# A change to a kernel

A Trainium2 kernel in Tile. Each change is traced through the code before it is run; then its result is given, and at the end why.

## The inputs

From the reference program:

~~~python
D_MODEL = 1024
BATCH = 1
SEQ = 1024
DEPTH = 1
N_MIXERS = 2
EPS = 1e-6
GDN_QK_HEADS = 8
GDN_V_HEADS = 16
GDN_HEAD_DIM = 128
GDN_CONV = 4
GDN_CHUNK = 64
GDN_QK_W = GDN_QK_HEADS * GDN_HEAD_DIM
GDN_V_W = GDN_V_HEADS * GDN_HEAD_DIM
GDN_CONV_W = 2 * GDN_QK_W + GDN_V_W
GDN_IN = GDN_CONV_W + GDN_V_W + 2 * GDN_V_HEADS
NSA_HEADS = 16
NSA_GROUPS = 4
NSA_HPG = NSA_HEADS // NSA_GROUPS
NSA_HEAD_DIM = 64
NSA_CMP_LEN = 32
NSA_CMP_STRIDE = 16
NSA_SLC_LEN = 64
NSA_TOP_K = 8
NSA_WINDOW = 512
NSA_QBLOCK = 128
NSA_Q_W = NSA_HEADS * NSA_HEAD_DIM
NSA_KV_W = NSA_GROUPS * NSA_HEAD_DIM
NSA_IN = 2 * NSA_Q_W + 6 * NSA_KV_W + 3 * NSA_HEADS
REL_BUCKETS = 32
REL_MAX_DIST = 128
NEG_INF = -1e30
N_HEADS_A = 4
HEAD_DIM_A = 64
W_A = N_HEADS_A * 2 * HEAD_DIM_A
N_HEADS_B = 4
HEAD_DIM_B = D_MODEL // 8
W_B = N_HEADS_B * HEAD_DIM_B
CONV_W = 4
Q_BLOCK = 128
MLSTM_CHUNK = 64
N_IN = 4 * W_A + 5 * W_B + 2 * N_HEADS_B + 2 * D_MODEL
_drawn_inputs = setup_inputs
def setup_inputs(seed=0):
    out = dict(first_inputs(seed))
    for name, value in second_inputs(seed + 1).items():
        if name != "x":
            out[name + "_2"] = value
    return out
def setup_inputs(seed=0):
    import zlib
    import numpy as np
    out = dict(_drawn_inputs(seed))
    spreads = {}
    factors = {'ada_b': 3.06}
    for name, (base, spread) in spreads.items():
        noise = np.random.default_rng([zlib.crc32(name.encode()), seed]).standard_normal(out[name].shape)
        drawn = base * np.exp(spread * noise) if base else spread * noise
        out[name] = jnp.asarray(drawn.astype(out[name].dtype))
    for name, factor in factors.items():
        out[name] = (out[name] * factor).astype(out[name].dtype)
    return out
~~~

## The kernel

This version passes the check below. Parts that the changes do not touch are left out, as marked.

~~~python
from collections import deque
from contextlib import ExitStack
import concourse.bass as bass
import concourse.tile as tile
from concourse import mybir
F32 = mybir.dt.float32
F32R = mybir.dt.float32r
AF = mybir.ActivationFunctionType
OP = mybir.AluOpType
PSUM = bass.MemoryType.PSUM
DRAM = bass.MemoryType.DRAM
T = 1024
D = 1024
# ... lines 14 to 16 left out
KD = D // 128
NCH = T // 128
def ap_of(a, offset, dims):
    return bass.AP(tensor=a.tensor, offset=a.offset + offset, ap=dims)
class Job:
    def __init__(self):
        self.done = self.ready = False
        self.out = None
class Pace:
# ... lines 26 to 29 left out
        self.slots, self.seen, self.count = {}, {}, {}
# ... lines 31 to 50 left out
    def ready(self, eng, boxes, write):
# ... lines 52 to 86 left out
    def cost(self, eng, op, outs, ins, args):
        n = 1
        for _, c in outs[0].ap[1:]:
# ... lines 90 to 106 left out
        if eng == "scalar":
            f = args.get("func", None)
# ... lines 109 to 117 left out
    def plan(self, eng, args, kw):
# ... lines 119 to 121 left out
        if kw.get("accum_out") is not None:
            outs.append(kw["accum_out"])
            ins = [a for a in ins if a is not outs[1]]
        box = lambda x: [b for b in map(self.box, x) if b]
        bo, bi = box(outs), box(ins)
        psum = box([a for a in ins if bass.MemoryType.PSUM in str(a.space)])
        return outs, ins, bo, bi, max(self.ready(eng, bo + psum, True), self.ready(eng, bi, False))
    def issue(self, eng, op, args, kw, plan):
        outs, ins, bo, bi, ready = plan
        start = max(self.t[eng], ready)
        if op == "dma_start":
            n = 4
            for _, c in outs[0].ap:
# ... lines 135 to 138 left out
        else:
# ... lines 140 to 144 left out
            if shared:
                self.port[eng].append((start, end))
        src = "dma" if op == "dma_start" else eng
        self.note(src, bo, end, True)
        self.note(src, bi, end, False)
        return start, end
class Engine:
    def __init__(self, net, name, eng):
        self.net, self.name, self.eng = net, name, eng
    def __getattr__(self, op):
        f = getattr(self.eng, op)
        def run(*args, **kw):
            net, pace = self.net, self.net.pace
            plan = pace.plan(None if self.name == "sync" else self.name, args, kw)
            if net.auto:
                start = max(plan[-1], pace.t[self.name]) if BUSY else plan[-1]
                slack = SLACK[self.name] + (net.es if self.name != "tensor" else 0)
                while start > pace.t["tensor"] + slack and net.fill():
# ... lines 163 to 187 left out
class Work:
    def __init__(self, net, slack):
        self.q, self.net, self.slack = deque(), net, slack
    def extend(self, items):
        for f, eng, *cond in items:
# ... lines 193 to 195 left out
            self.q.append((f, eng, *cond, *[None] * (2 - len(cond))))
    def due(self, force):
        f, eng, after, stage = self.q[0]
        if stage and stage not in self.net.past:
# ... lines 200 to 206 left out
        ap = after and after()
        return ap is None or pace.there(ap) <= (max(t, pace.t[eng]) if self is self.net.hot else t)
    def run(self, force=False):
        n = 0
        while self.q and self.due(force):
# ... lines 212 to 216 left out
    def flush(self):
        while self.q:
            self.q.popleft()[0]()
class Net:
    def __init__(self, ctx, tc, ins, out):
# ... lines 222 to 227 left out
        self.hp = pool(name="acts", bufs=16)
        self.wp = pool(name="weights", bufs=3)
        self.dp = pool(name="scratch", bufs=1, space=DRAM)
        self.pp = pool(name="pproj", bufs=2, space=PSUM)
        self.gp = pool(name="psmall", bufs=2, space=PSUM)
        self.gs = pool(name="pscan", bufs=2, space=PSUM)
        self.queue = deque()
        self.cur = self.parked = None
        self.hot, self.cold, self.side, self.lazy = (Work(self, x) for x in SLK)
# ... lines 237 to 242 stand in the diff
    def ps(self, name="g"):
        return self.gp.tile([128, 512], F32, name=name, tag="g")
    def pss(self, name):
        return self.gs.tile([128, 512], F32, name=name, tag="s")
    def act_slot(self, name):
        return self.hp.tile([128, 1024], F32R, name=name, tag="H")
    def big(self, tag):
        return self.sp.tile([128, 1024], F32, name=tag, tag=tag, bufs=2)
    def const(self, shape, name, dt=F32):
        return self.cp.tile(shape, dt, name=name)
    def split_lo(self, lo, full, hi, eng=None):
        if eng is None:
            t = self.pace.t
            eng = self.nc.gpsimd if t["gpsimd"] + self.pen < max(t["vector"], t["tensor"]) else self.nc.vector
        eng.tensor_tensor(lo, full, hi.bitcast(F32), OP.subtract)
    def step(self):
# ... lines 259 to 263 left out
        for job in (self.parked, self.cur):
            if job is None:
                continue
            try:
                if (next(job.gen) == "blocked" and job is self.cur and self.parked is None and self.queue
                        and ("scan", 0) not in self.past):
# ... lines 270 to 284 left out
    def defer(self):
        auto, self.auto = self.auto, False
        n = sum(w.run() for w in self.order)
# ... lines 288 to 295 left out
    def pump(self, main):
        for n in main:
            if not self.auto:
                for _ in range(n or 0):
                    self.step()
    def wait(self, job):
        n = self.n
        while not job.ready:
# ... lines 304 to 306 left out
    def drain(self, work):
        while work.q:
            self.step()
        return ()
    def need(self, job):
        while not job.done:
            self.step()
        if not job.ready:
            self.hot.flush()
    def wspec(self, w, row0, col0, m, n, stride):
        spec = dict(w=w, row0=row0, col0=col0, m=m, n=n, stride=stride, idx=len(self.wseq), ahead=2)
# ... lines 318 to 324 stand in the diff
            s["raw"] = raw[:, :n * m].rearrange("p (k c) -> p k c", c=m)
# ... lines 326 to 332 stand in the diff
            if s["m"] == 32:
                s["pair"] = t[:, :64 * s["n"]].rearrange("p (k x c) -> p k x c", x=2, c=32)
                self.nc.scalar.copy(s["pair"][:, :, 0], s["raw"])
                return
# ... lines 337 to 343 stand in the diff
                s["lo"] = s["pair"][:, :, 1]
                self.split_lo(s["lo"], s["raw"], s["pair"][:, :, 0])
                return
            s["lo"] = self.wp.tile([128, 512], F32R, name="wlo", tag="wlo")[:, :s["n"] * s["m"]]
            self.split_lo(s["lo"], s["raw"].rearrange("p k c -> p (k c)"), s["hi"])
    def wget(self, spec):
        i = spec["idx"]
        self.wlo(i)
        n = spec["ahead"]
        for d in range(n):
            self.whi(i + d + 1)
        for d in range(n, n + 2):
            self.wload(i + d + 1)
        if "pair" in spec:
            return [spec["pair"][:, k].rearrange("p x c -> p (x c)") for k in range(spec["n"])]
        v = [spec[x].rearrange("p (k c) -> p k c", c=spec["m"]) for x in ("hi", "lo")]
        return [(v[0][:, k], v[1][:, k]) for k in range(spec["n"])]
    def wnext(self, spec):
        for d in range(spec["ahead"]):
            self.wlo(spec["idx"] + d + 1)
    def mm3(self, out, wt, mv, start, stop):
        nc = self.nc
        nc.tensor.matmul(out, wt[0], mv[0], start=start, stop=False)
        nc.tensor.matmul(out, wt[0], mv[1], start=False, stop=False)
        nc.tensor.matmul(out, wt[1], mv[0], start=False, stop=stop)
    def product(self, w, col0, m, stride, acts, evac, halves=(0, 1), hook=None, after=None,
                pairs=None):
        job = Job()
        nk = w.shape[-2] // 128
        specs = [self.wspec(w, q * 128, col0, m, min(4, nk - q), stride) for q in range(0, nk, 4)]
        def gen():
            a = acts()
            yield from self.hold(job)
            ps = self.pp.tile([128, 1024], F32, name="proj", tag="pp")
            order = pairs or [(k, h) for k in range(nk) for h in halves]
            for n, (k, h) in enumerate(order):
                s = specs[k // 4]
                if "wt" not in s:
                    s["wt"] = self.wget(s)
                while len(a) <= k or a[k][h] is None or not self.there(a[k][h][1], False):
                    yield "later"
                self.mm3(ps[:m, h * 512:h * 512 + 512], s["wt"][k % 4], a[k][h], k == 0, k == nk - 1)
                if k % 4 == 0 and h == halves[-1]:
                    self.wnext(s)
                if n + 1 < len(order):
                    yield
                if hook and h == halves[-1]:
                    hook(k)
            while after and after not in self.past:
                yield "blocked"
            self.evacuate(evac(ps, job), ps, job)
        job.gen = gen()
        return job
    def hold(self, job):
        while len(self.held) > 1 and not self.held[0].ready:
            yield
        self.held = [*self.held[-1:], job]
    def narrow(self, w, col0, stride, acts, evac, pairs, psum=None, weights=None):
        job = Job()
        specs = [] if weights else [self.wspec(w, q * 128, col0, 32, 4, stride) for q in (0, 4)]
        def gen():
            a = acts()
            if psum:
                ps = psum()
            else:
                yield from self.hold(job)
                p = self.pp.tile([128, 1024], F32, name="proj", tag="pp")
                ps = [p[:, :512], p[:, 512:]]
            for k, h in pairs:
# ... lines 413 to 416 left out
                while len(a) <= k or a[k][h] is None or not self.there(a[k][h][1], False):
                    yield "later"
                for v in range(2):
                    self.nc.tensor.matmul(ps[h][:64], wt, a[k][h][v], start=k == 0 and v == 0, stop=k == KD - 1 and v == 1)
# ... lines 421 to 424 left out
            self.evacuate(evac(ps, job), ps[1], job)
        job.gen = gen()
        return job
    def evacuate(self, items, ps, job):
        self.hot.extend((*x, lambda: ps) for x in items)
        self.hot.extend([(lambda: setattr(job, "ready", True), 0)])
    def together(self, *jobs):
        todo = list(jobs)
        while todo:
            for j in tuple(todo):
                try:
                    r = next(j.gen)
# ... lines 437 to 444 left out
    def consts(self):
# ... lines 446 to 448 left out
        def rows(key, *parts):
            t = self.sp.tile([128, 128], F32, name=key, tag="softplus", bufs=3)
            n = 0
            for name, ap in parts:
                m = ap.shape[0]
                nc.sync.dma_start(t[n:n + m, :], ap)
                self.col[name] = (key, n, m)
                n += m
            self.rows[key] = t, n
        def late():
# ... lines 459 to 461 left out
            nc.sync.dma_start(self.prm[:, 0], ap_of(i["gdn_dt_bias"], 0, [[0, 128], [1, HV]]))
            nc.sync.dma_start(self.prm[:, 1], ap_of(i["gdn_a_log"], 0, [[0, 128], [1, HV]]))
# ... lines 464 to 481 left out
        self.cond = self.const([128, KD], "cond")
        nc.scalar.activation(self.cond, self.ones[:, :KD], AF.Silu)
# ... lines 484 to 496 left out
    def columns(self, *keys):
        for key in keys:
            src, m = self.rows[key]
# ... lines 500 to 502 left out
    def p(self, name, k=None):
        key, n, m = self.col[name]
# ... lines 505 to 512 left out
    def modulated(self):
        nc, i = self.nc, self.i
        tiles = {}
# ... lines 516 to 580 left out
        def hidden(k, half):
            if half == 0:
                self.hid_t[k] = self.act_slot("hid_hi"), self.act_slot("hid_lo")
            hi, lo = self.hid_t[k]
# ... lines 585 to 594 left out
        pair = self.sp.tile([128, KD, 2, 32], F32R, name="ba_w", tag="Vl", bufs=1)
# ... lines 596 to 615 left out
        w, sums = {}, {}
# ... lines 617 to 623 left out
        def product(ct, k0):
            if k0 == 0:
                sums[ct] = self.sp.tile([128, 128], F32, name="adga", tag="adgs", bufs=4)
            for k in range(4):
                c = cond[:, k0 + k:k0 + k + 1]
                if k0 + k:
                    nc.vector.scalar_tensor_tensor(sums[ct], w[0][:, k], c, sums[ct], op0=OP.mult, op1=OP.add)
                else:
                    nc.vector.tensor_scalar(sums[ct], w[0][:, k], c, None, op0=OP.mult)
            self.lent = False
        def add(c0):
            p = self.ps()
            for q in range(4):
                nc.tensor.matmul(p[:, q:q + 1], sums[c0 + q], self.ones[:, 0:1], start=True, stop=True)
            m = slice(16 + c0, 20 + c0)
            nc.vector.tensor_tensor(self.mod[:, m], p[:, :4], self.p("ada_b")[:, m], OP.add)
        def item(f, *a):
            return lambda: f(*a)
        for ct in range(KD):
# ... lines 643 to 744 left out
    def chan(self, col0, ct, alloc, after, pairs=None):
        def evac(ps, job):
            job.out = alloc()
            return self.conv_items(job.out, ps, lambda t: self.convw[:, t * 32 + ct:t * 32 + ct + 1])
        return self.product(self.i["gdn_w_in"], col0, 128, 6176, lambda: self.hid, evac,
                            after=after if after[1] >= 0 else None, pairs=pairs)
# ... lines 751 to 758 left out
    def job_z(self, h, pairs=None):
        j = h // 2
        def evac(ps, job):
            job.out = self.big("z") if j % 2 == 0 else self.sp.tile([128, 1024], F32, name="z", tag="v", bufs=4)
            return [(lambda: self.nc.scalar.activation(job.out, ps, AF.Silu), 0.6)]
        def hook(k):
# ... lines 765 to 767 left out
        return self.product(self.i["gdn_w_in"], 4096 + h * 128, 128, 6176, lambda: self.hid, evac, hook=hook,
                            after=(("v", j - 1) if j % 2 else ("finish", j - 2)) if j else None, pairs=pairs)
    def decay_rows(self, gt):
        nc = self.nc
        gdram = self.dp.tile([128, 128], F32, name="gdram")
        nc.sync.dma_start(gdram, gt)
        raw = self.sp.tile([128, 512], F32, name="graw", tag="ktok", bufs=2)
# ... lines 775 to 796 left out
            def f():
                p = self.ps("gb")
                nc.tensor.matmul(p, self.gsel[:, q, h:h + 1].to_broadcast([128, 128]), self.grow, start=True, stop=True)
                for n in range(4):
                    s = self.gc[:, 4 * q + n, h:h + 1]
                    nc.vector.scalar_tensor_tensor(e[:, 4 * q + n], p[:, n * 128:(n + 1) * 128], s, self.past0,
                                                   op0=OP.subtract, op1=OP.min)
# ... lines 804 to 809 left out
    def prep_k(self, j, job):
        nc, sp = self.nc, self.sp
# ... lines 812 to 822 left out
        def evac(q, p):
# ... lines 824 to 852 left out
    def prep_v(self, j, jobs):
        nc, sp, S = self.nc, self.sp, self.G[j]
        v = S["v"] = [sp.tile([128, 4, 256], F32, name="v", tag="v", bufs=4) for _ in range(2)]
        for a in range(2):
            yield from self.wait(jobs[a])
            def evac(q, p):
# ... lines 859 to 861 left out
    def prep_q(self, j, job):
        nc, sp, S = self.nc, self.sp, self.G[j]
# ... lines 864 to 867 left out
        def evac(q, p):
# ... lines 869 to 881 left out
    def blocks(self, j):
        nc, sp = self.nc, self.sp
# ... lines 884 to 888 left out
        half = slice(0, 64), slice(64, 128)
# ... lines 890 to 902 left out
            def f():
                nc.vector.tensor_tensor(t, Vl[:, 0:n, r:r + 1].to_broadcast([128, n, m]),
                                        Ul[:, r:r + 1, r + 1:].to_broadcast([128, n, m]), OP.mult)
                nc.vector.tensor_tensor(Vl[:, 0:n, r + 1:], Vl[:, 0:n, r + 1:], t, OP.subtract)
# ... lines 907 to 913 left out
        def get():
            for b, c0 in ((0, 0), (2, 0), (1, 32)):
                nc.sync.dma_start(self.VT[32 * b:32 * b + 32, :, c0:c0 + 32],
                                  vtd[16 * b:16 * b + 16].rearrange("u s c -> s u c"))
            for b in (1, 3, 0, 2):
                s = slice(32 * b, 32 * b + 32)
                nc.sync.dma_start(self.V[s, :, s], vd[16 * b:16 * b + 16].rearrange("u s c -> s u c"))
# ... lines 921 to 923 left out
    def levels(self, j):
        nc, sp, S = self.nc, self.sp, self.G[j]
# ... lines 926 to 930 left out
        half = [(slice(64 * q, 64 * q + 32), slice(64 * q + 32, 64 * q + 64)) for q in range(2)]
# ... lines 932 to 949 left out
        lo, hi = slice(0, 64), slice(64, 128)
# ... lines 951 to 970 left out
        nc, sp, S = self.nc, self.sp, self.G[j]
# ... lines 972 to 1033 left out
        nc, sp, S = self.nc, self.sp, self.G[j]
# ... lines 1035 to 1070 left out
    def work(self, name):
        return self.tc.tile_pool(name=name, bufs=2, reuse_waits="tile")
# ... lines 1073 to 1087 left out
        for n, ahead in enumerate(AH):
            self.wseq[n].update(idx=n, ahead=ahead)
        both = Job()
        both.gen = self.together(ba, K[0], Z[0][0])
# ... lines 1092 to 1123 left out
        self.order = [self.hot, self.cold, self.side, self.lazy]
# ... lines 1125 to 1154 left out
    def oload(self, r, h, bufs=5):
# ... lines 1156 to 1179 left out
    def out_jobs(self):
# ... lines 1181 to 1186 left out
        ps = {}
# ... lines 1188 to 1191 left out
        def evac(r, g, c):
            gate = self.gate[:, g * 512:(g + 1) * 512]
# ... lines 1194 to 1206 left out
        def product(r, g, h, cs, start, end, last=None):
            w = [spec[r, g, h][x] for x in ("hi", "lo")]
            while not self.osplit_there(r, h):
                yield "later"
            for c in cs:
                while start and not self.there(ps[r, g][c]):
                    yield "later"
                m = slice(c * 128, c * 128 + 128)
                self.mm3(ps[r, g][c], [o[:, m] for o in self.osp[r, h]], w, start, end is not None)
                if end and c % 2:
                    end(r, g, c)
                if last and c == cs[-1]:
                    last()
                yield
        def rounds(r, g, hs, ahead, start=True, end=evac):
            part = lambda h, cs, last=None: product(r, g, h, cs, start and h == hs[0], end if h == hs[-1] else None, last)
            for h in hs:
# ... lines 1224 to 1230 left out
                if h in (hs[0], hs[-2]):
                    t = spec[r, g, h + 1]
                    yield from part(h, (0, 1), lambda: self.wnext(s))
                    ahead(h)
                    self.wlo(t["idx"])
                    yield from part(h + 1, (0, 1))
                    ahead(h + 1)
# ... lines 1238 to 1241 left out
                else:
                    yield from part(h, (0, 1), lambda: self.wnext(s))
                    ahead(h)
# ... lines 1245 to 1259 left out
        def gen_a():
            while not all(j.ready for j in self.held):
# ... lines 1262 to 1267 left out
        def part_load(h):
            self.osplit(1, h - HV + 2)
            if len(self.part) < 2:
                t = self.sp.tile([128, 1024], F32, name="part", tag="h2", bufs=4)
                self.nc.sync.dma_start(t, self.pdram[len(self.part)])
                self.part.append(t)
# ... lines 1274 to 1279 left out
        def gen_c():
# ... lines 1281 to 1284 left out
            self.past.add("out")
            for k in self.unsplit_h():
                self.h2split(k)
        self.out_a, self.out_b, self.out_c = Job(), Job(), Job()
        self.out_a.gen, self.out_b.gen, self.out_c.gen = gen_a(), gen_b(), gen_c()
    def unsplit_h(self):
        return [k for k in self.hv if self.h2[k][0] is None]
    def h2split(self, k):
        v = self.hv[k]
        t = self.act_slot("h2hl")
        self.nc.scalar.copy(t[:, :512], v)
        self.split_lo(t[:, 512:], v, t[:, :512])
        self.h2[k][0] = t[:, :512], t[:, 512:]
    def out_phase(self):
        sp = self.sp
        self.hot.slack, self.es = OHS, OES
        self.pen = OPEN
        self.gate = self.bcast(self.gated, 1024, "gateb", sp, bufs=1)
        self.xdram = [self.dp.tile([128, 1024], F32, name=f"xdram{t}") for t in range(NCH)]
        self.h2 = [[None, None] for _ in range(KD)]
# ... lines 1305 to 1313 left out
    def norm_tokens(self, r):
        nc, sp = self.nc, self.sp
        x = []
        def load():
            if len(x) < 4:
                x.append(sp.tile([128, 1024], F32, name="x1", tag="x1", bufs=4))
# ... lines 1320 to 1322 left out
        for n, g in enumerate((0, 1) if r else (1, 0)):
            s = slice(g * 512, (g + 1) * 512)
            for q in range(4):
                while (r, g, q) not in self.yT:
# ... lines 1327 to 1347 left out
        for q in range(4):
            h.append(sp.tile([128, 1024], F32, name="h2", tag="h2", bufs=4))
# ... lines 1350 to 1354 left out
        for k in range(KD):
            p = self.pss("ht") if k % 2 else self.ps()
# ... lines 1357 to 1359 left out
            if r:
                t = self.act_slot("h2hl")
                nc.scalar.activation(t[:, :512], p, AF.Copy, scale=w)
                nc.vector.scalar_tensor_tensor(t[:, 512:], p, w, t[:, :512].bitcast(F32), op0=OP.mult, op1=OP.subtract)
                self.h2[k][1] = t[:, :512], t[:, 512:]
            else:
                self.hv[k] = sp.tile([128, 512], F32, name="hv", tag="hv", bufs=8)
                nc.vector.tensor_scalar(self.hv[k], p, w, None, op0=OP.mult)
                if "out" in self.past:
                    self.h2split(k)
            if k % 2:
                q = k // 2
# ... lines 1372 to 1379 stand in the diff
        for q in range(2):
            p = self.ps()
            for n in range(4):
                self.nc.tensor.transpose(p[:, n * 128:(n + 1) * 128],
                                         xT[:, (4 * q + n) * 128:(4 * q + n + 1) * 128], self.ident)
            evac(q, p)
            yield fill
    def qk_tiles(self, kind, h):
        def tile_(n):
# ... lines 1389 to 1392 left out
    def qk_items(self, kind, t, ps, s):
        nc = self.nc
        rows = slice(0, 64), slice(64, 128)
        def high(c, d):
            return lambda: nc.scalar.copy(t[c][d, s], ps[rows[c], s]), "scalar"
        def low(c, dst, d):
            return lambda: nc.vector.tensor_tensor(dst[d, s], ps[rows[c], s], t[c][rows[c], s].bitcast(F32),
                                                   OP.subtract), "vector"
# ... lines 1401 to 1404 left out
    def block2_jobs(self):
        nc, i = self.nc, self.i
        def plain(col0, tag, bufs, kind, m=128, after=None):
            def evac(ps, job):
                job.out = self.t4(tag, tag, bufs)
                dst, src = job.out[:m], ps[:m]
                if kind == "dve":
                    return [(lambda: nc.vector.tensor_copy(dst, src), 1.2)]
                return [(lambda: nc.scalar.activation(dst, src, kind), 0.5)]
            return self.pin(col0, evac, m, after=after)
        def first(col0, half, kind, store):
            def evac(ps, job):
                s = slice(512 * half, 512 * half + 512)
                if half == 0:
                    store[col0] = (self.qk_tiles(kind, 0) if kind in "qk" else
                                   self.mp.tile([128, 1024], F32, name="first", tag="M"))
                job.out = store[col0]
# ... lines 1422 to 1425 left out
            return self.pin(col0, evac, halves=(half,))
        def qk(col0, kind, h):
            def evac(ps, job):
                job.out = self.qk_tiles(kind, h)
                return self.qk_items(kind, job.out, ps, slice(0, 1024))
            return self.pin(col0, evac)
        def convd(col0, name, c, h):
            def evac(ps, job):
                job.out = self.t4(name, "qk", 6) if h else self.mp.tile([128, 1024], F32, name=name, tag="N", bufs=6)
                return self.conv_items(job.out, ps, lambda t: self.p("conv_qk", t * 8 + c))
            return self.pin(col0, evac)
# ... lines 1437 to 1439 left out
        def sums(ps, job):
            job.out = self.t4("prob", "prob", 4)[:8]
            def add(q, h):
                d, p = job.out[:, 512 * h:512 * h + 512], ps[h][32 * q:32 * q + 8]
                if q:
                    return lambda: nc.vector.tensor_tensor(d, p, d, OP.add), "vector"
                return lambda: nc.scalar.copy(d, p), "scalar"
            return [add(q, h) for q in range(2) for h in range(2)]
        self.igfg = self.narrow(i["w_in_2"], 4608, 6664, lambda: self.h2, sums, [(k, h) for k in range(KD) for h in range(2)])
        self.pre.append([first(c, 1, k, store) for c, k in kinds])
        self.ajobs = [self.pre[1]]
        for h in range(1, 4):
            o = h * 128
            self.ajobs.append([qk(o, "q", h), qk(512 + o, "k", h),
                               plain(1024 + o, "xT", 2, AF.Copy), plain(1536 + o, "zT", 2, AF.Silu)])
        self.mjobs = []
        for h in range(4):
            o = h * 128
            self.mjobs.append([convd(2560 + o, "kT", 4 + h, h), plain(3072 + o, "xT", 2, AF.Copy, after=("mv", h - 1) if h else None),
                               convd(2048 + o, "qT", h, h), plain(3584 + o, "xT", 2, AF.Sigmoid, after=("mo", h - 1)),
# ... lines 1460 to 1494 stand in the diff
        nc = self.nc
        def hi():
            self.macts[k] = (self.act_slot("mhi"), self.act_slot("mlo"))
            nc.scalar.copy(self.macts[k][0], self.merged[k])
        def lo():
            h, l = self.macts[k]
            for c, eng in ((0, nc.vector), (1, nc.gpsimd)):
                s = slice(512 * c, 512 * c + 512)
                self.split_lo(l[:, s], self.merged[k][:, s], h[:, s], eng)
        return [(hi, 0.5), (lo, 0.7)]
    def att_consts(self):
# ... lines 1506 to 1514 left out
        nc.sync.dma_start(lq.rearrange("p a d -> p (a d)"), ap_of(i["lambda_qk_2"], 0, [[0, 128], [1, 256]]))
# ... lines 1516 to 1522 left out
        nc.vector.tensor_scalar(self.nlam, e[:, 1:2], lam_init, None, op0=OP.subtract)
        nc.vector.tensor_tensor(self.nlam, self.nlam, e[:, 0:1], OP.subtract)
        self.na = self.sp.tile([128, 4], F32, name="na", bufs=1)
        nc.vector.tensor_scalar(self.na, self.p("norm_a"), 1.0 - lam_init, None, op0=OP.mult)
    def attention(self, h):
        nc, sp = self.nc, self.sp
# ... lines 1529 to 1535 left out
        yield from self.token_major(vT, lambda q, p: nc.scalar.copy(
            v[:, 4 * q:4 * q + 4].rearrange("p n d -> p (n d)"), p), 1)
        if h == 3:
            self.past.add(("mo", -1))
        y = sp.tile([128, 8, 128], F32, name="y", tag="y", bufs=1)
        ssy = sp.tile([128, 8], F32, name="ssy", tag="ssy")
        sums = sp.tile([128, 2, 8], F32, name="sums", tag="sums")
        junk = sp.tile([128, 128], F32, name="junk", tag="junk", bufs=1)
        prob, pTs = {}, {}
        def scores(i, c):
            S = 128 * (i + 1)
            q = qs[c][:, i * 128:(i + 1) * 128]
            t = prob[i, c] = self.t4("prob", "prob", 4)[:, :S]
            mx = sp.tile([128, 2], F32, name="mx", tag="mx", bufs=4)
            for n, a in enumerate(range(0, S, 512)):
                b = min(S, a + 512)
                sc = self.pss("sc")
# ... lines 1553 to 1560 left out
            nc.scalar.activation(t, t, AF.Exp, bias=mx[:, n:n + 1], scale=0.125, accum_out=sums[:, c, i:i + 1])
        def combine(i):
            rt = sp.tile([128, 1], F32, name="rt", tag="rt")
            nc.vector.reciprocal(rt, sums[:, 1, i:i + 1])
            nc.vector.scalar_tensor_tensor(rt, rt, self.nlam, sums[:, 0, i:i + 1], op0=OP.mult, op1=OP.mult)
            nc.vector.scalar_tensor_tensor(prob[i, 0], prob[i, 1], rt, prob[i, 0], op0=OP.mult, op1=OP.add)
        def transposes(i):
            pT = pTs[i] = sp.tile([128, 8, 128], F32, name="pT", tag="pT", bufs=1)
            for q in range(0, i + 1, 4):
# ... lines 1570 to 1575 left out
                nc.scalar.copy(dst, p[:, :m * 128])
# ... lines 1577 to 1605 left out
        nc.vector.scalar_tensor_tensor(ro, sums[:, 0], EPS, sums[:, 0], op0=OP.mult, op1=OP.mult)
# ... lines 1607 to 1611 left out
        yield from self.head_out(self.ya, y, ro, self.na[:, h:h + 1], jobs[3].out)
    def head_out(self, store, y, ro, w, zT):
        nc = self.nc
        for q, eng in ((0, nc.vector), (1, nc.gpsimd)):
            s = slice(4 * q, 4 * q + 4)
            eng.tensor_tensor(y[:, s], y[:, s], ro[:, s, None].to_broadcast([128, 4, 128]), OP.mult)
        out = (self.mp.tile([128, 1024], F32, name="yh", tag="M") if store is self.ya else
               self.mp.tile([128, 1024], F32, name="yh", tag="N", bufs=6))
        yield 3
        def evac(q, p):
            s = slice(512 * q, 512 * q + 512)
            nc.vector.scalar_tensor_tensor(out[:, s], p, w, zT[:, s], op0=OP.mult, op1=OP.mult)
        yield from self.token_major(y.rearrange("p n d -> p (n d)"), evac, 1)
        store.append(out)
    def mlstm_gates(self):
        nc, sp, i = self.nc, self.sp, self.i
# ... lines 1628 to 1631 left out
        nc.sync.dma_start(bi, ap_of(i["b_if_2"], 0, [[1, 4], [1, 1]]))
        bf = tl([128, 4], "b_f")
        nc.sync.dma_start(bf, ap_of(i["b_if_2"], 4, [[0, 128], [1, 4]]))
# ... lines 1635 to 1666 left out
        nc.vector.tensor_tensor(r1, b, m, OP.subtract)
        rd = self.dp.tile([4, 1024], F32, name="rdram")
        nc.sync.dma_start(rd, r1)
        self.rdram = rd
        nc.vector.tensor_tensor(pack[0:4], ic, b, OP.subtract)
# ... lines 1672 to 1674 left out
        nc.vector.tensor_tensor(dc[:, :, None], bL, mL, OP.subtract)
        nc.vector.tensor_tensor(c3(pack[96:100]), c3(pack[0:4]), dc[:, :, None].to_broadcast([4, 8, 128]), OP.add)
        nc.vector.tensor_tensor(dc, dc, mp, OP.add)
        dd = self.dp.tile([4, 8], F32, name="ddram")
        nc.sync.dma_start(dd, dc)
        self.decay = tl([128, 4, 8], "decay")
        nc.sync.dma_start(self.decay.rearrange("p h n -> p (h n)"), ap_of(dd, 0, [[0, 128], [1, 32]]))
# ... lines 1682 to 1685 left out
        for q in range(2):
# ... lines 1687 to 1691 left out
            s = slice(4 * q, 4 * q + 4)
# ... lines 1693 to 1697 left out
    def mlstm(self, h):
        nc, sp = self.nc, self.sp
        jobs = self.mjobs[h]
        Dm = sp.tile([128, 8, 128], F32, name="Dm", tag="prob", bufs=4)
        nc.sync.dma_start(Dm, ap_of(self.rdram, h * 1024, [[0, 128], [128, 8], [1, 128]]))
# ... lines 1703 to 1714 left out
        yield from self.token_major(jobs[1].out, lambda q, p: nc.scalar.copy(
            v1[:, 4 * q:4 * q + 4, :128], p.rearrange("p (n d) -> p n d", d=128)), 1)
        self.past.add(("mv", h))
# ... lines 1718 to 1720 left out
        yield from self.token_major(jobs[3].out, lambda q, p: nc.scalar.copy(flat(ot, q), p), 1)
        self.past.add(("mo", h))
# ... lines 1723 to 1726 left out
        def ahead(n):
            ch = slice(n * 128, (n + 1) * 128)
            p = self.pss("kq")
            nc.tensor.matmul(p[:, :128], kT[:, ch], qT[:, ch], start=True, stop=True)
            P[n] = sp.tile([128, 128], F32, name="P", tag="P")
            nc.vector.scalar_tensor_tensor(P[n], p[:, :128], 128 ** -0.5, Dm[:, n], op0=OP.mult, op1=OP.mult)
            if n + 1 < NCH:
                vw = sp.tile([128, 129], F32, name="vw", tag="vw")
                nc.gpsimd.tensor_scalar(vw, v1[:, n], self.wk[:, n, h:h + 1], None, op0=OP.mult)
                pS = self.pss("kv")
                nc.tensor.matmul(pS[:, :129], kt[:, n], vw, start=True, stop=True)
                st[n + 1] = sp.tile([128, 129], F32, name="st", tag="st", bufs=3)
                if n:
                    nc.vector.scalar_tensor_tensor(st[n + 1], st[n], self.decay[:, h, n:n + 1], pS[:, :129],
                                                   op0=OP.mult, op1=OP.add)
                else:
                    nc.vector.tensor_copy(st[n + 1], pS[:, :129])
        def out(n):
            ch = slice(n * 128, (n + 1) * 128)
# ... lines 1746 to 1761 left out
        ahead(0)
        yield 1
        for n in range(NCH):
            if n + 1 < NCH:
                ahead(n + 1)
# ... lines 1767 to 1772 left out
        yield from self.head_out(self.yb, y, ro, self.p("norm_b", h), jobs[4].out)
    def heads(self):
        self.ya, self.yb = [], []
# ... lines 1776 to 1780 left out
        yield from self.mlstm_gates()
        for h in range(4):
            if h:
                self.queue.extend(self.ajobs[h + 1] if h < 3 else self.mjobs[0])
            yield from self.attention(h)
        for h in range(4):
            if h < 3:
                self.queue.extend(self.mjobs[h + 1])
# ... lines 1789 to 1806 stand in the diff
        nc, i, sp = self.nc, self.i, self.sp
        wo, X = {}, {}
        def split(k):
            for c in range(2):
                spec = self.wo[k][c]
                for d in range(4):
                    self.wload(spec["idx"] + d)
                if k == 0:
                    self.wlo(spec["idx"])
                    wo[k, c] = (spec["hi"], spec["lo"])
                    continue
                hi, lo = (sp.tile([128, 512], F32R, name=x_, tag="wo", bufs=28) for x_ in ("wohi", "wolo"))
                raw = spec["raw"][:, 0]
                nc.scalar.copy(hi, raw)
                self.split_lo(lo, raw, hi, nc.vector if c else nc.gpsimd)
                wo[k, c] = (hi, lo)
# ... lines 1823 to 1825 left out
        def step(t, k, c, p):
            s = slice(t * 128, (t + 1) * 128)
            self.mm3(p, (self.macts[k][0][:, s], self.macts[k][1][:, s]), wo[k, c], k == 0, k == KD - 1)
# ... lines 1829 to 1832 left out
        def post(t, ss, pn):
            nc.vector.tensor_tensor(ss[:, 0:1], ss[:, 0:1], ss[:, 1:2], OP.add)
            ro = self.rsqrt_mean(ss[:, 0:1], D, "rfin")
            for c in range(2):
                s = slice(c * 512, c * 512 + 512)
                nc.vector.scalar_tensor_tensor(pn[:, s], pn[:, s], ro, X[t][:, s], op0=OP.mult, op1=OP.add)
                nc.sync.dma_start(self.out[0, t * 128:(t + 1) * 128, s], pn[:, s])
        def new():
            return sp.tile([128, 2], F32, name="ss", tag="ss"), self.mp.tile([128, 1024], F32, name="o", tag="N", bufs=6)
        def wide():
            p = self.pp.tile([128, 1024], F32, name="po", tag="pp")
            return [p[:, :512], p[:, 512:]]
        split(0)
        P = [wide(), wide(), [self.ps(), self.ps()], [self.pss("po"), self.pss("po")]]
        for k in range(KD):
            if k + 1 < KD:
# ... lines 1849 to 1855 stand in the diff
            if k == 0:
                for ts in ((2, 3), (0, 1)):
                    for c in range(2):
                        for t in ts:
                            step(t, k, c, P[t][c])
                continue
            for t in range(4):
                for c in range(2):
                    step(t, k, c, P[t][c])
                if k == KD - 1:
# ... lines 1866 to 1869 left out
        for t in range(4, NCH):
            load(t)
            st = new()
            p = wide() if t < 6 else [self.ps(), self.ps()] if t < 7 else [self.pss("po"), self.pss("po")]
            for c in range(2):
                for k in range(KD):
# ... lines 1876 to 1879 left out
    def run(self):
        with self.tc.manual_schedule():
# ... lines 1882 to 1886 left out
            self.gp0 = self.ctx.enter_context(self.tc.tile_pool(name="gate0", bufs=1, reuse_waits="tile"))
# ... lines 1888 to 1893 left out
_INS = ["x", "c", "ada_w", "ada_b", "norm_g", "gdn_w_in", "gdn_conv_w", "gdn_a_log", "gdn_dt_bias", "gdn_norm_w",
        "gdn_w_out", "final_g", "norm_pre_2", "norm_post_2", "w_in_2", "b_if_2", "conv_qk_2", "lambda_qk_2",
        "norm_a_2", "norm_b_2", "w_a_2", "w_b_2", "w_out_2"]
# ... lines 1897 to 1899 left out
def kernel(**inputs):
# ... lines 1901 to 1905 left out
    for name in _INS:
        a = np.ascontiguousarray(inputs[name])
        arrays[f"in_{name}"] = a
        ins[name] = nc.dram_tensor(f"in_{name}", a.shape, mybir.dt.from_np(a.dtype), kind="ExternalInput").ap()
    out = nc.dram_tensor("out_0", (1, T, D), F32, kind="ExternalOutput").ap()
# ... lines 1911 to 1914 left out
~~~

## The check

Each version is built for the chip and then run in the instruction-level simulator with its race detector on. The run must end, and the outputs must be finite and agree with the reference within bounds. A version can fail by a data race, a semaphore race, a deadlock, NaN or inf, wrong values, a read of memory that it has not written, or a refusal by the build. The simulator fills memory that was never written with NaN and refuses most reads of bytes that still belong to an earlier tile. Tile gives a tile its slot at its first write; tiles of one tag take their slots in the order in which the code first writes them, while other ready work may be reordered; a deadlock over slots is found when the kernel is built.

## Change 1, to the kernel above

~~~diff
--- before.py
+++ after.py
@@ -237,6 +237,7 @@
         self.order = [self.cold, self.hot, self.side, self.lazy]
         self.n, self.past, self.held = 0, set(), []
         self.wseq, self.wn = [], 0
+        self.wlimit = None
         self.es = 0.0
         self.osp, self.oraw, self.lent = {}, {}, False
         self.pen = 0.6
@@ -318,7 +319,7 @@
         self.wseq.append(spec)
         return spec
     def wload(self, i):
-        if i < len(self.wseq) and "raw" not in self.wseq[i]:
+        if i < (self.wlimit or len(self.wseq)) and "raw" not in self.wseq[i]:
             s = self.wseq[i]
             n, m, st = s["n"], s["m"], s["stride"]
             raw = self.wp.tile([128, 512], F32, name="wraw", tag="wraw")
@@ -326,7 +327,7 @@
             self.nc.sync.dma_start(s["raw"], ap_of(s["w"], s["row0"] * st + s["col0"],
                                                    [[st, 128], [128 * st, n], [1, m]]))
     def whi(self, i):
-        if i < len(self.wseq) and not {"hi", "pair"} & self.wseq[i].keys():
+        if i < (self.wlimit or len(self.wseq)) and not {"hi", "pair"} & self.wseq[i].keys():
             self.wload(i)
             s = self.wseq[i]
             t = self.wp.tile([128, 512], F32R, name="whi", tag="whi")
@@ -337,7 +338,7 @@
             s["hi"] = t[:, :s["n"] * s["m"]]
             self.nc.scalar.copy(s["hi"], s["raw"].rearrange("p k c -> p (k c)"))
     def wlo(self, i):
-        if i < len(self.wseq) and "lo" not in self.wseq[i]:
+        if i < (self.wlimit or len(self.wseq)) and "lo" not in self.wseq[i]:
             self.whi(i)
             s = self.wseq[i]
             if s["m"] == 32:
@@ -1372,8 +1373,8 @@
                 nc.gpsimd.tensor_scalar(x[q], x[q], r1[:, q:q + 1], None, op0=OP.mult)
                 nc.sync.dma_start(self.xdram[4 * r + q], x[q])
             yield 1
-    def pin(self, col0, evac, m=128, halves=(0, 1), after=None):
-        return self.product(self.i["w_in_2"], col0, m, 6664, lambda: self.h2, evac, halves, after=after)
+    def pin(self, col0, evac, m=128, halves=(0, 1), after=None, hook=None):
+        return self.product(self.i["w_in_2"], col0, m, 6664, lambda: self.h2, evac, halves, after=after, hook=hook)
     def t4(self, name, tag, bufs=2):
         return self.sp.tile([128, 1024], F32, name=name, tag=tag, bufs=bufs)
     def token_major(self, xT, evac, fill):
@@ -1460,35 +1461,46 @@
                                plain(4096 + o, "zT", 2, AF.Silu)])
         self.merged, self.gates2 = {}, {}
         self.cjobs = []
-        def gate(ct, br):
+        def gate(ct, br, hook=None):
             def evac(ps, job):
-                g = (self.gp0.tile([128, 1024], F32, name="gate0", tag="gate0") if (ct, br) in ((0, 0), (7, 1)) else
-                     self.t4("gate", "gate", 3))
-                self.gates2[ct, br] = g
-                r = [(lambda: nc.scalar.activation(g, ps, AF.Sigmoid), 0.6)]
-                if (ct, br) == (7, 1):
-                    for k in range(3):
-                        r += self.merge_split(k)
-                return r
-            return self.pin(4616 + 1024 * br + ct * 128, evac)
-        def branch(ct, br):
+                g = (self.gp0.tile([128, 1024], F32, name="gate0", tag="gate0") if (ct, br) == (0, 0) else
+                     self.t4("gate", "gate", 4))
+                (self.gates2 if (ct, br) == (0, 0) else self.gpend)[ct, br] = g
+                return [(lambda: nc.scalar.activation(g, ps, AF.Sigmoid), 0.6)]
+            return self.pin(4616 + 1024 * br + ct * 128, evac, hook=hook)
+        def branch(n):
+            ct, br = order[n]
+            def acts():
+                for key in order[n:n + 2]:
+                    self.gate_load(*key)
+                return self.yacts[4 * br:4 * br + 4]
             def evac(ps, job):
                 g = self.gates2.pop((ct, br))
                 if br == 0:
                     m = self.merged[ct] = (self.mp.tile([128, 1024], F32, name="merged", tag="M") if ct < 4 else
                                            self.mp.tile([128, 1024], F32, name="merged", tag="N", bufs=6))
-                    return [(lambda: nc.vector.tensor_tensor(m, ps, g, OP.mult), 1.2),
-                            *(x for k in ((3, 4) if ct == 6 else ()) for x in self.merge_split(k))]
+                    return [(lambda: nc.vector.tensor_tensor(m, ps, g, OP.mult), 1.2)]
                 m = self.merged[ct]
                 eng = nc.vector if ct >= 6 else nc.gpsimd
                 return [(lambda: nc.vector.tensor_tensor(g, ps, g, OP.mult), 1.2),
                         (lambda: eng.tensor_tensor(m, m, g, OP.add), 0.3),
-                        *(x for k in ((6, 5) if ct == 6 else ()) for x in self.merge_split(k))]
-            return self.product(i["w_b_2" if br else "w_a_2"], ct * 128, 128, 1024,
-                                lambda: self.yacts[4 * br:4 * br + 4], evac)
-        for ct in range(6):
-            self.cjobs += [gate(ct, 0), gate(ct, 1), branch(ct, 0), branch(ct, 1)]
-        self.cjobs += [f(ct, br) for f in (gate, branch) for ct in (6, 7) for br in (0, 1)]
+                        *(self.merge_split(ct) if ct < 6 else ())]
+            return self.product(i["w_b_2" if br else "w_a_2"], ct * 128, 128, 1024, acts, evac)
+        def ahead(k):
+            if "sums" in self.past and k > 2 and not self.qraw[0]:
+                self.quad_load(0, 0)
+                self.quad_load(0, 1)
+            elif "sums" in self.past and k > 4 and len(self.qw) < 2:
+                self.quad_prep(len(self.qw))
+        self.gpend, self.gdram = {}, {}
+        self.yacts = [None] * 8
+        self.T, self.t3, self.qraw, self.qw = {}, [], [{} for _ in self.QUADS], {}
+        order = [(ct, br) for c in range(0, KD, 2) for br in range(2) for ct in (c, c + 1)]
+        self.cjobs = [gate(0, 0), gate(0, 1), gate(1, 0), gate(1, 1, ahead)]
+        self.first_branch = self.wlimit = len(self.wseq)
+        quads = Job()
+        quads.gen = self.quads()
+        self.cjobs += [quads, *map(branch, range(len(order)))]
         self.macts = {}
         self.wo = [[self.wspec(i["w_out_2"], k * 128, c * 512, 512, 1, 1024) for c in range(2)] for k in range(KD)]
     def merge_split(self, k):
@@ -1789,18 +1801,147 @@
             else:
                 self.queue.append(self.cjobs[0])
             yield from self.mlstm(h)
+    QUADS = range(2, KD)
+    def gate_store(self):
+        for key in list(self.gpend):
+            self.gdram[key] = self.dp.tile([128, 1024], F32, name=f"gdram{key[0]}{key[1]}")
+            self.nc.sync.dma_start(self.gdram[key], self.gpend.pop(key))
+    def gate_load(self, ct, br):
+        if (ct, br) not in self.gates2:
+            self.gates2[ct, br] = self.t4("gate", "gate", 4)
+            self.nc.sync.dma_start(self.gates2[ct, br], self.gdram[ct, br])
+    def quad_load(self, q, half):
+        if q >= len(self.QUADS):
+            return
+        ct, R = self.QUADS[q], self.qraw[q]
+        for c, k in (((0, 1),) if half else ((0, 0), (1, 0), (1, 1))):
+            if c:
+                t = self.sp.tile([128, 512], F32, name="qraw", tag=("F", "F3")[q % 2], bufs=3 + q % 2)
+            else:
+                t = self.wp.tile([128, 512], F32, name="wraw", tag="wraw")
+            R[c, k] = t
+            self.nc.sync.dma_start(t.rearrange("p (k c) -> p k c", c=128),
+                                   ap_of(self.i["w_in_2"], 512 * k * 6664 + 4616 + 1024 * c + ct * 128,
+                                         [[6664, 128], [128 * 6664, 4], [1, 128]]))
+    def quad_prep(self, n):
+        nc = self.nc
+        q, p = divmod(n, 7)
+        if q >= len(self.QUADS):
+            return
+        R = self.qraw[q]
+        sub = lambda d, a, b: nc.vector.tensor_tensor(d, a, b, OP.subtract)
+        if p == 1:
+            R["s1"] = self.sp.tile([128, 512], F32, name="s1", tag=("F", "F3")[q % 2], bufs=3 + q % 2)
+            nc.vector.tensor_tensor(R["s1"], R[1, 0], R[1, 1], OP.add)
+            sub(R[1, 0], R[0, 0], R[1, 0])
+            sub(R[0, 0], R["s1"], R[0, 0])
+        if p == 5:
+            sub(R[0, 1], R[0, 1], R[0, 0])
+        src = R[((0, 0), (0, 0), (0, 1), "s1", (1, 0), (0, 1), (1, 1))[p]]
+        hi = self.wp.tile([128, 512], F32R, name="whi", tag="whi")
+        lo = self.wp.tile([128, 512], F32R, name="wlo", tag="wlo")
+        nc.scalar.copy(hi, src)
+        self.split_lo(lo, src, hi)
+        self.qw[n] = [x.rearrange("p (k c) -> p k c", c=128) for x in (hi, lo)]
+    def third(self, k):
+        hi, lo = self.h2[k][1]
+        self.nc.scalar.copy(hi, self.t3[k])
+        self.split_lo(lo, self.t3[k], hi)
+    def quads(self):
+        nc = self.nc
+        while "sums" not in self.past:
+            yield "later"
+        last = len(self.QUADS) - 1
+        if not self.qraw[0]:
+            self.quad_load(0, 0)
+            self.quad_load(0, 1)
+        for n in range(len(self.qw), 2):
+            self.quad_prep(n)
+        for q, ct in enumerate(self.QUADS):
+            ga, gb = self.t4("gate", "gate", 4), self.t4("gate", "gate", 4)
+            g = {(x, y): t[:, 512 * y:512 * y + 512] for x, t in enumerate((ga, gb)) for y in range(2)}
+            add = lambda d, p, e: nc.vector.tensor_tensor(d, p, e, OP.add)
+            sig = lambda d, s: nc.scalar.activation(d, s, AF.Sigmoid)
+            for p in range(7):
+                n = 7 * q + p
+                self.quad_prep(n + 2)
+                if p == 0:
+                    self.quad_load(q + 1, 0)
+                if p == 4:
+                    self.quad_load(q + 1, 1)
+                if q == last and p >= 5:
+                    self.wlimit = None
+                    self.wlo(self.first_branch + p - 5)
+                ps = self.pss("quad") if p % 2 else self.ps("quad")
+                w = self.qw.pop(n)
+                for j in range(4):
+                    mv = (self.h2[j][0], self.T.get((2, j)), self.h2[4 + j][0], self.T.get((1, j)), self.h2[j][1],
+                          self.h2[4 + j][1], self.T.get((4, j)))[p]
+                    self.mm3(ps, (w[0][:, j], w[1][:, j]), mv, j == 0, j == 3)
+                    yield
+                if p == 0:
+                    nc.scalar.copy(g[0, 1], ps)
+                elif p == 1:
+                    add(g[1, 0], ps, g[0, 1])
+                elif p == 3:
+                    add(g[0, 1], ps, g[1, 0])
+                else:
+                    x, y = {2: ((0, 0), (0, 1)), 4: ((1, 1), (0, 1)), 5: ((0, 1), (0, 1)), 6: ((1, 0), (1, 0))}[p]
+                    add(g[x], ps, g[y])
+                    if p == 4:
+                        add(g[1, 0], ps, g[1, 0])
+                    sig(g[x], g[x])
+                if q == 0 and p < 2:
+                    self.third(2 * p)
+                    self.third(2 * p + 1)
+                if p == 2:
+                    self.gate_store()
+                if q == last:
+                    for y in ((), (), (0,), (1,), (2, 6), (3, 7), (4, 5))[p]:
+                        self.y_split(y)
+            self.gpend[ct, 0], self.gpend[ct, 1] = ga, gb
+        for key in ((0, 0), (1, 0)):
+            if key not in self.gpend:
+                self.gate_load(*key)
+        self.gate_store()
+    def y_split(self, n):
+        nc = self.nc
+        y = (self.ya + self.yb)[n]
+        hi, lo = ((self.act_slot(x) if n >= 6 else
+                   self.sp.tile([128, 1024], F32R, name=x, tag="T", bufs=12)) for x in ("yhi", "ylo"))
+        nc.scalar.copy(hi, y)
+        for c, eng in ((0, nc.vector), (1, nc.gpsimd)):
+            s = slice(512 * c, 512 * c + 512)
+            self.split_lo(lo[:, s], y[:, s], hi[:, s], eng)
+        self.yacts[n] = [(hi[:, :512], lo[:, :512]), (hi[:, 512:], lo[:, 512:])]
     def merge(self):
         nc, sp = self.nc, self.sp
-        self.yacts = []
         self.queue.extend(self.cjobs[1:])
-        for y in self.ya + self.yb:
-            hi, lo = (sp.tile([128, 1024], F32R, name=x, tag="ysp", bufs=16) for x in ("yhi", "ylo"))
-            nc.scalar.copy(hi, y)
-            for c, eng in ((0, nc.vector), (1, nc.gpsimd)):
-                s = slice(512 * c, 512 * c + 512)
-                self.split_lo(lo[:, s], y[:, s], hi[:, s], eng)
-            self.yacts.append([(hi[:, :512], lo[:, :512]), (hi[:, 512:], lo[:, 512:])])
-            yield 3
+        tt = {(x, k): sp.tile([128, 1024], F32R, name="tsum", tag="T", bufs=12) for x in (2, 1, 4) for k in range(4)}
+        sub = lambda d, a, b: nc.vector.tensor_tensor(d, a, b, OP.subtract)
+        def whole(k, r, tag, bufs, eng=nc.vector):
+            t = sp.tile([128, 512], F32, name="whole", tag=tag, bufs=bufs)
+            hi, lo = (x.bitcast(F32) for x in self.h2[k][r])
+            eng.tensor_tensor(t, hi, lo, OP.add)
+            return t
+        def split(x, k, src):
+            t = tt[x, k]
+            nc.scalar.copy(t[:, :512], src)
+            self.split_lo(t[:, 512:], src, t[:, :512])
+            self.T[x, k] = t[:, :512], t[:, 512:]
+        for k in range(4):
+            b11, b12, b22 = whole(k, 0, "F", 3), whole(k, 1, "F3", 4), whole(k + 4, 1, "F", 3)
+            sub(b11, b12, b11)
+            split(1, k, b11)
+            sub(b12, b22, b12)
+            self.t3.append(b12)
+            sub(b22, b22, b11)
+            split(2, k, b22)
+            b21 = whole(k + 4, 0, "F", 3, nc.gpsimd)
+            sub(b21, b21, b22)
+            split(4, k, b21)
+            yield 0
+        self.past.add("sums")
         self.need(self.cjobs[-1])
         self.auto = False
     def final(self):
@@ -1849,7 +1990,7 @@
                 split(k + 1)
             if k == 0:
                 self.npost = self.bcast(i["norm_post_2"], 1024, "npost", sp, bufs=1)
-                for f, _ in self.merge_split(7):
+                for f, _ in self.merge_split(6) + self.merge_split(7):
                     f()
             if k >= 4:
                 load(k - 4)
~~~

### Trace

1. Hunks in order.
 - `wlimit` is new state. It caps `wload`, `whi` and `wlo` (tags wraw, whi, wlo, 3 slots each).
 - `pin` and `gate` gain `hook`. Only four gates stay ordinary products, and tag `gate` goes from 3 to 4 slots.
 - `branch` follows the list `order` and reloads gates from DRAM tiles.
 - `ahead`, `quad_load`, `quad_prep`, `third` and `quads` compute gates 2 to 7 with seven products each. They use tags F (3), F3 (4) and T (12), and PSUM tags g and s.
 - `y_split` moves into the last quad: y0 to y5 in T, y6 and y7 in H.
 - `merge` builds the sums. `final` splits merged 6 and 7.

2. Algebra of the weights. With A11=R[0,0], A21=R[1,0], A22=R[1,1] and A12=R[0,1], p=1 gives s1=A21+A22, then `sub(R[1, 0], R[0, 0], R[1, 0])` = A11-A21, then R[0,0]=s1-A11. At p=5 R[0,1]=A12-(s1-A11). The sources in turn are A11, S2, A12, S1, S3, S4 and A22. Each overwrite comes after the `hi`/`lo` split of the old value in program order, so the tile history orders it.

3. Algebra of the activations. `merge` forms T1=b12-b11, T3=b22-b12 and T2=b22-T1. T[4] holds b21-T2, the negative of the textbook T4. The `mv` list pairs A11·B11, S2·T2, A12·B21, S1·T1, S3·T3, S4·B22 and A22·T[4].

4. Sums of products.
 - p0: g01=P1. p1: g10=P1+P6. p2: g00=P1+P2.
 - p3: g01=P1+P6+P5. p4: g11=that+P7, and g10 gains P7.
 - p5: g01 gains S4·B22. p6: g10 gains the negated product.
 
 These are the four right blocks, and each is sent to Sigmoid only when complete. Values hold.

5. Does `third` destroy h2[k][1] too early? It overwrites k=0..3 after p0 and p1 of q=0. Gate(1,1) precedes `quads` in `cjobs`, so its matmuls are already written, and `whole` read the old values before "sums". Later quads use h2[j][1] only at p=4, where T3 is wanted.

6. Weight slots. `ahead` loads at k=3 and preps at k=5 and 6. Gate(1,1)'s second spec plus preps 0 and 1 make three whi tiles. In steady state n, n+1 and n+2 are live, the third taking the slot of n-1. In the last quad `quad_prep(n + 2)` returns at p=5 and p=6, and `self.wlo(self.first_branch + p - 5)` takes the freed slots. `wlimit = None` comes before that call, so the call is not suppressed. Each branch has one spec of n=4, so `first_branch` and the next index are branches 0 and 1.

7. F3 at q=0, p=0. Four t3 tiles fill it, and `quad_load(1, 0)` asks for two more before `third(0)` and `third(1)` are written. Is that a cycle? The sync queue waits for these two calls' copy and subtract. The copy follows only p0's evacuation on ScalarE, and the subtract comes before p1's add. p0 needs weights already loaded. No link returns to the blocked DMA, so this is a delay.

8. Tag `gate` at q=0. (0,1), (1,0) and (1,1) hold three slots and `ga` takes the fourth at p0. `gb` is first written at p1 by `add(g[1, 0], ...)`, while `gate_store` is written only after p2. So VectorE waits for a store written later.
 - The store sits on sync behind the DMAs of step 7, whose releases come before that add.
 - It reads gates whose Sigmoid does not need the blocked add.
 - Writing p2's matmuls is not hindered, since p3's weight work precedes the blocked add and p2 uses the other g slot.
 
 Program order on each engine contains no cycle. A builder that kept one global order across engines would stick at steps 7 and 8, and lines showing such a rule are not printed. For q≥1, two old plus two new tiles fit four slots.

9. Can `gate_store` read a gate not yet written? The Sigmoid of gate(1,1) is a `hot` item queued when its product ends. Twelve more `mm3` groups pass before the store. The scheduling lines are partly left out, but the item waits on its own PSUM tile, and it likely runs before the store.

10. T slots in the last quad. T[2] is last read at p1, freeing four for y0 (p2) and y1 (p3). T[1] is last read at p3, freeing four for y2 and y3. T[4] ends at p6, where y4 and y5 are written after the matmuls. Slots come from a free pool, so 12 tiles suffice.

11. H has 16 slots, all held by h2. After p2 of the last quad eight are free, and y6 and y7 take four. All h2 readers end by p5. `merge_split` for ct<6 takes 12, and 12+4=16. Numbers 6 and 7 are split in `final`, after the last branch releases y6 and y7. M and N are reused only after `y_split` has read the old y tiles.

12. DRAM gates. Every key except (0,0) is stored: three at q0's p2, then each pair during the next quad, the last pair at the end. `gate_load` of (1,0) follows its store, and the remaining loads come in branches. Names such as `gdram01` are distinct. `order[n:n + 2]` is short at n=15, harmlessly. The tiles are Tile's own, so the RAW from store to load is tracked.

13. Operands and space. Each VectorE add has at most one PSUM input, and GpSimd gets only SBUF. Quad outputs are 512 fp32 columns, one bank as the Trainium skill's PSUM page requires, with `start` only at j=0 in a tile of its own. Counting the named tags, 64+12=76 KiB becomes 48+16+6+8=78 KiB per partition. The pool total cannot be formed.

14. The algebra, slot counts, weight windows and reloads close on printed lines. The riskiest access is `gb`'s first write, which waits on a later `gate_store`. It is closed by that store depending only on finished gates and on `third(0)` and `third(1)`, all free of the blocked add. A slot deadlock at build is the leading alternative, then space. The forecast is a pass.

Verdict before the run: it passes the check (chance of passing: 66 in 100).

### Result

The version passed the check.

## Why change 1 passed

A near version deadlocked:

~~~text
DeadlockException: Deadlock detected!
Tile qraw_16040 (needed by I-16041, InstDMACopy from kernel.py::169) is waiting for a slot of tag 'F3' of pool 'merge' (bufs=4); all of that tag's slots are held by whole_15766, whole_15834, whole_15911, whole_15983.
Tile whole_15988 (needed by I-15992, InstTensorTensor from kernel.py::169) is waiting for a slot of tag 'F' of pool 'merge' (bufs=3); all of that tag's slots are held by qraw_15953, qraw_15955, whole_15971.
If the tiles on a line above must be live at the same time, raise bufs= for their tag or give some of them another tag.
  line 2052, in kernel: with tile.TileContext(nc) as tc:
~~~

From that version to this one (the hunks that bear on the fault; 2 others are left out):

~~~diff
--- before.py
+++ after.py
@@ -1488,9 +1488,9 @@
             return self.product(i["w_b_2" if br else "w_a_2"], ct * 128, 128, 1024, acts, evac)
         def ahead(k):
-            if k == 1:
+            if "sums" in self.past and k > 2 and not self.qraw[0]:
                 self.quad_load(0, 0)
                 self.quad_load(0, 1)
-            elif k in (3, 5):
-                self.quad_prep(k // 2 - 1)
+            elif "sums" in self.past and k > 4 and len(self.qw) < 2:
+                self.quad_prep(len(self.qw))
         self.gpend, self.gdram = {}, {}
         self.yacts = [None] * 8
@@ -1853,9 +1853,10 @@
             yield "later"
         last = len(self.QUADS) - 1
+        if not self.qraw[0]:
+            self.quad_load(0, 0)
+            self.quad_load(0, 1)
+        for n in range(len(self.qw), 2):
+            self.quad_prep(n)
         for q, ct in enumerate(self.QUADS):
-            job = Job()
-            yield from self.hold(job)
-            ps = self.pp.tile([128, 1024], F32, name="proj", tag="pp")
-            a, b, c = ps[:, :512], ps[:, 512:], self.ps()
             ga, gb = self.t4("gate", "gate", 4), self.t4("gate", "gate", 4)
             g = {(x, y): t[:, 512 * y:512 * y + 512] for x, t in enumerate((ga, gb)) for y in range(2)}
~~~

The place most easily broken is tag F, three slots, shared by `merge`'s `whole` tiles and quad 0's `qraw` and `s1`. For one k, `sub(b22, b22, b11)` needs b11 and b22 live together. Two early `qraw` tiles leave a single slot.

The near version's hook loaded at `if k == 1:`, while `merge` was still forming the sums. The message shows exactly that: F held by qraw_15953, qraw_15955 and whole_15971, with whole_15988 waiting. By the code, whole_15971 is b11 and whole_15988 is b22 of k=3. b11 cannot go until b22 exists. The `qraw` tiles are last read in `quad_prep(4)` and `quad_prep(6)`. Those need weight slots freed by products such as p=1, which reads `self.T.get((2, j))`, whose j=3 tile is split from that b22. The F3 line, four `whole` tiles awaiting `third`, is likely a consequence.

This version tests `"sums" in self.past` before loading, and `merge` adds "sums" only after its last split is written. If the hook misses that moment, `quads` loads after its own wait. All `whole` tiles of F are then first written ahead of the `qraw` tiles, and two `qraw` plus `s1` fit three slots. The rule, first writes in code order within a tag, comes from the check's stated terms; the message confirms the held slots.

On a chip. No chip run of this version is shown, and a pass in the simulator leaves that open.

The trace in hindsight. The pass was reached without testing the main risk. Step 7 counted F3 but no step counted F, where b11 and b22 meet two `qraw` tiles. Step 6 used the hook's k=3, 5 and 6 without its `"sums" in self.past` guard, the line that matters. Step 14 ranked `gb`'s slot as riskiest instead.

One clause of step 2 is too broad: A21 in R[1, 0] is overwritten without ever being split, after the add for s1 has read it. VectorE program order and the tile history still keep it safe.

The pass settles the doubts of steps 7 and 8 about build order and of step 13 about pool space. Step 9 rested partly on left-out scheduling lines.

To carry over. When prefetched tiles share a tag with another generator's temporaries, count the tag at the earliest point the prefetch can fire, and find the condition that puts the temporaries' first writes ahead of it.
